# Low-part operand of the gated linear-attention state update: staging buffers and full-height correction matmul in `comp_kv` / `scan_k`

A Trainium2 kernel in Tile, reviewed for correctness before it was run.

## The reference

~~~python
import math
import jax, jax.numpy as jnp
from jax import lax
import numpy as np
D_MODEL = 1024
BATCH = 1
SEQ = 2048
DEPTH = 1
CHUNK = 64
N_MIXERS = 4
EPS = 1e-6
GLA_HEADS = 4
GLA_DK = (D_MODEL // 2) // GLA_HEADS
GLA_DV = D_MODEL // GLA_HEADS
GLA_GATE_RANK = 16
GLA_TAU = 16.0
GLA_IN = 2 * GLA_HEADS * GLA_DK + 2 * GLA_HEADS * GLA_DV + GLA_GATE_RANK
POOL_WINDOWS = (2, 4, 8, 16)
POOL_GROUPS = len(POOL_WINDOWS)
POOL_GW = D_MODEL // POOL_GROUPS
SSD_DINNER = 2 * D_MODEL
SSD_HEADDIM = 64
SSD_HEADS = SSD_DINNER // SSD_HEADDIM
SSD_GROUPS = 4
SSD_HPG = SSD_HEADS // SSD_GROUPS
SSD_STATE = 128
SSD_CONV = 4
SSD_CONV_DIM = SSD_DINNER + 2 * SSD_GROUPS * SSD_STATE
SSD_IN = SSD_DINNER + SSD_CONV_DIM + SSD_HEADS
SB_HEADS = 16
SB_HEADDIM = D_MODEL // SB_HEADS
SB_QBLOCK = 128
FFN_DIM = 2816
FFN_CONV = 3
kernel_name = 'hybrid_chunk_causal_encoder'
def rms_normalize(x):
    xf = x.astype(jnp.float32)
    y = xf * lax.rsqrt(jnp.mean(xf * xf, axis=-1, keepdims=True) + EPS)
    return y.astype(x.dtype)
def rmsnorm(x, w):
    return rms_normalize(x) * w
def causal_dwconv(u, w, b):
    K = w.shape[0]
    L = u.shape[1]
    up = jnp.pad(u, ((0, 0), (K - 1, 0), (0, 0)))
    out = up[:, K - 1:K - 1 + L] * w[K - 1] + b
    for k in range(K - 1):
        out = out + up[:, k:k + L] * w[k]
    return out
def to_chunks(a):
    b_, l_ = a.shape[:2]
    return jnp.moveaxis(a.reshape(b_, l_ // CHUNK, CHUNK, *a.shape[2:]), 1, 0)
def from_chunks(a):
    a = jnp.moveaxis(a, 0, 1)
    return a.reshape(a.shape[0], a.shape[1] * a.shape[2], *a.shape[3:])
def gla_mixer(h, w_in, w_gate2, b_gate, norm_w, w_out):
    b_, l_, _ = h.shape
    hk, hv = GLA_HEADS * GLA_DK, GLA_HEADS * GLA_DV
    proj = h @ w_in
    q, k, v, r, glr = jnp.split(proj, [hk, 2 * hk, 2 * hk + hv, 2 * hk + 2 * hv], axis=-1)
    q = q.reshape(b_, l_, GLA_HEADS, GLA_DK).astype(jnp.float32) * (GLA_DK ** -0.5)
    k = k.reshape(b_, l_, GLA_HEADS, GLA_DK).astype(jnp.float32)
    v = v.reshape(b_, l_, GLA_HEADS, GLA_DV).astype(jnp.float32)
    log_a = jax.nn.log_sigmoid((glr @ w_gate2 + b_gate).astype(jnp.float32)) / GLA_TAU
    log_a = log_a.reshape(b_, l_, GLA_HEADS, GLA_DK)
    qc, kc, vc, lac = to_chunks(q), to_chunks(k), to_chunks(v), to_chunks(log_a)
    g = jnp.cumsum(lac, axis=2)
    g_end = g[:, :, -1]
    k_dec = kc * jnp.exp(g_end[:, :, None] - g)
    def body(state, inp):
        q_c, kd_c, v_c, ge_c = inp
        state = state * jnp.exp(ge_c)[..., None] + jnp.einsum('bshk,bshv->bhkv', kd_c, v_c)
        o = jnp.einsum('bqhk,bhkv->bqhv', q_c, state)
        return state, o
    s0 = jnp.zeros((b_, GLA_HEADS, GLA_DK, GLA_DV), jnp.float32)
    _, o = lax.scan(body, s0, (qc, k_dec, vc, g_end))
    o = rms_normalize(from_chunks(o)).reshape(b_, l_, hv) * norm_w
    o = o.astype(h.dtype) * jax.nn.silu(r)
    return o @ w_out
def pool_mixer(h, w_grp, b_grp, scale):
    b_, l_, d_ = h.shape
    hf = h.astype(jnp.float32)
    cs = jnp.concatenate([jnp.zeros((b_, 1, d_), jnp.float32), jnp.cumsum(hf, axis=1)], axis=1)
    t1 = jnp.arange(1, l_ + 1, dtype=jnp.float32)
    outs = []
    for gi, win in enumerate(POOL_WINDOWS):
        sl = slice(gi * POOL_GW, (gi + 1) * POOL_GW)
        c = cs[..., sl]
        lower = jnp.concatenate([jnp.zeros((b_, win - 1, POOL_GW), jnp.float32), c[:, :l_ + 1 - win]], axis=1)
        mean = (c[:, 1:] - lower) / jnp.minimum(t1, float(win))[None, :, None]
        dlt = (mean - hf[..., sl]).astype(h.dtype)
        outs.append(dlt @ w_grp[gi] + b_grp[gi])
    return jnp.concatenate(outs, axis=-1) * scale
def ssd_mixer(h, w_in, conv_w, conv_b, dt_bias, a_log, d_skip, norm_w, w_out):
    b_, l_, _ = h.shape
    G, HG, P, N = SSD_GROUPS, SSD_HPG, SSD_HEADDIM, SSD_STATE
    proj = h @ w_in
    z, xbc, dt = jnp.split(proj, [SSD_DINNER, SSD_DINNER + SSD_CONV_DIM], axis=-1)
    xbc = jax.nn.silu(causal_dwconv(xbc, conv_w, conv_b))
    xs, bm, cm = jnp.split(xbc, [SSD_DINNER, SSD_DINNER + G * N], axis=-1)
    xs = xs.reshape(b_, l_, G, HG, P)
    bm = bm.reshape(b_, l_, G, N)
    cm = cm.reshape(b_, l_, G, N)
    dt = jax.nn.softplus((dt + dt_bias).astype(jnp.float32)).reshape(b_, l_, G, HG)
    a_h = -jnp.exp(a_log.astype(jnp.float32)).reshape(G, HG)
    causal = jnp.tril(jnp.ones((CHUNK, CHUNK), bool))
    def body(state, inp):
        x_c, b_c, c_c, dt_c = inp
        acs = jnp.cumsum(dt_c * a_h, axis=1)
        seg = acs[:, :, None] - acs[:, None, :]
        lmat = jnp.exp(jnp.where(causal[None, :, :, None, None], seg, -jnp.inf))
        xdt = x_c * dt_c[..., None]
        cb = jnp.einsum('btgn,bsgn->btsg', c_c, b_c)
        y = jnp.einsum('btsg,btsgh,bsghp->btghp', cb, lmat, xdt)
        y = y + jnp.einsum('btgn,bghpn,btgh->btghp', c_c, state, jnp.exp(acs))
        decay_end = jnp.exp(acs[:, -1:] - acs)
        state = state * jnp.exp(acs[:, -1])[..., None, None] + jnp.einsum('bsgn,bsgh,bsghp->bghpn', b_c, decay_end, xdt)
        return state, y
    s0 = jnp.zeros((b_, G, HG, P, N), jnp.float32)
    _, ys = lax.scan(body, s0, (to_chunks(xs), to_chunks(bm), to_chunks(cm), to_chunks(dt)))
    y = from_chunks(ys) + d_skip.reshape(G, HG)[..., None] * xs
    y = y.reshape(b_, l_, SSD_DINNER) * jax.nn.silu(z)
    y = rms_normalize(y.reshape(b_, l_, G, SSD_DINNER // G)).reshape(b_, l_, SSD_DINNER) * norm_w
    return y.astype(h.dtype) @ w_out
def sb_mixer(h, w_qkv, w_out):
    b_, l_, _ = h.shape
    q, k, v = jnp.split(h @ w_qkv, 3, axis=-1)
    q = q.reshape(b_, l_, SB_HEADS, SB_HEADDIM).transpose(0, 2, 1, 3) * (SB_HEADDIM ** -0.5)
    k = k.reshape(b_, l_, SB_HEADS, SB_HEADDIM).transpose(0, 2, 1, 3)
    v = v.reshape(b_, l_, SB_HEADS, SB_HEADDIM).transpose(0, 2, 1, 3)
    nb = l_ // SB_QBLOCK
    qb = jnp.moveaxis(q.reshape(b_, SB_HEADS, nb, SB_QBLOCK, SB_HEADDIM), 2, 0)
    starts = jnp.arange(nb, dtype=jnp.int32) * SB_QBLOCK
    key_pos = jnp.arange(l_, dtype=jnp.int32)
    def block(inp):
        q_i, start = inp
        zt = jnp.einsum('bhqd,bhkd->bhqk', q_i, k).astype(jnp.float32)
        qpos = start + jnp.arange(SB_QBLOCK, dtype=jnp.int32)
        mask = key_pos[None, :] < qpos[:, None]
        log_1mb = jnp.where(mask, jax.nn.log_sigmoid(-zt), 0.0)
        rc = lax.cumsum(log_1mb, axis=3, reverse=True)
        surv = jnp.concatenate([rc[..., 1:], jnp.zeros_like(rc[..., :1])], axis=-1)
        att = jnp.where(mask, jnp.exp(jax.nn.log_sigmoid(zt) + surv), 0.0)
        return jnp.einsum('bhqk,bhkd->bhqd', att.astype(v.dtype), v)
    o = lax.map(block, (qb, starts))
    o = jnp.moveaxis(o, 0, 2).reshape(b_, SB_HEADS, l_, SB_HEADDIM)
    o = o.transpose(0, 2, 1, 3).reshape(b_, l_, D_MODEL)
    return o @ w_out
def conv_ffn(h, w_up, conv_w, conv_b, w_down):
    u = causal_dwconv(h @ w_up, conv_w, conv_b)
    g, val = jnp.split(u, 2, axis=-1)
    return (jax.nn.silu(g) * val) @ w_down
def setup_inputs(seed: int = 0) -> dict:
    key = jax.random.key(seed)
    ks = list(jax.random.split(key, 40))
    f32 = jnp.float32
    def nrm(i, shape, scale):
        return jax.random.normal(ks[i], shape, f32) * scale
    n_a = len(range(0, DEPTH, N_MIXERS))
    n_b = len(range(1, DEPTH, N_MIXERS))
    n_c = len(range(2, DEPTH, N_MIXERS))
    n_d = len(range(3, DEPTH, N_MIXERS))
    dt0 = jnp.exp(jax.random.uniform(ks[20], (n_c, SSD_HEADS), f32) * (math.log(0.1) - math.log(0.001)) + math.log(0.001))
    return {
        'x': nrm(0, (BATCH, SEQ, D_MODEL), 1.0),
        'mix_norm_w': 1.0 + nrm(1, (DEPTH, D_MODEL), 0.02),
        'ffn_norm_w': 1.0 + nrm(2, (DEPTH, D_MODEL), 0.02),
        'final_norm_w': 1.0 + nrm(3, (D_MODEL,), 0.02),
        'gla_w_in': nrm(4, (n_a, D_MODEL, GLA_IN), D_MODEL ** -0.5),
        'gla_w_gate2': nrm(5, (n_a, GLA_GATE_RANK, GLA_HEADS * GLA_DK), GLA_GATE_RANK ** -0.5),
        'gla_b_gate': nrm(6, (n_a, GLA_HEADS * GLA_DK), 0.1),
        'gla_norm_w': 1.0 + nrm(7, (n_a, GLA_HEADS * GLA_DV), 0.02),
        'gla_w_out': nrm(8, (n_a, GLA_HEADS * GLA_DV, D_MODEL), (GLA_HEADS * GLA_DV) ** -0.5),
        'pool_w': nrm(9, (n_b, POOL_GROUPS, POOL_GW, POOL_GW), POOL_GW ** -0.5),
        'pool_b': nrm(10, (n_b, POOL_GROUPS, POOL_GW), 0.02),
        'pool_scale': 1.0 + nrm(11, (n_b, D_MODEL), 0.02),
        'ssd_w_in': nrm(12, (n_c, D_MODEL, SSD_IN), D_MODEL ** -0.5),
        'ssd_conv_w': nrm(13, (n_c, SSD_CONV, SSD_CONV_DIM), SSD_CONV ** -0.5),
        'ssd_conv_b': nrm(14, (n_c, SSD_CONV_DIM), 0.02),
        'ssd_dt_bias': dt0 + jnp.log(-jnp.expm1(-dt0)),
        'ssd_a_log': jnp.log(jax.random.uniform(ks[15], (n_c, SSD_HEADS), f32, 1.0, 16.0)),
        'ssd_d': 1.0 + nrm(16, (n_c, SSD_HEADS), 0.02),
        'ssd_norm_w': 1.0 + nrm(17, (n_c, SSD_DINNER), 0.02),
        'ssd_w_out': nrm(18, (n_c, SSD_DINNER, D_MODEL), SSD_DINNER ** -0.5),
        'sb_w_qkv': nrm(19, (n_d, D_MODEL, 3 * D_MODEL), D_MODEL ** -0.5),
        'sb_w_out': nrm(21, (n_d, D_MODEL, D_MODEL), D_MODEL ** -0.5),
        'ffn_w_up': nrm(22, (DEPTH, D_MODEL, 2 * FFN_DIM), D_MODEL ** -0.5),
        'ffn_conv_w': nrm(23, (DEPTH, FFN_CONV, 2 * FFN_DIM), FFN_CONV ** -0.5),
        'ffn_conv_b': nrm(24, (DEPTH, 2 * FFN_DIM), 0.02),
        'ffn_w_down': nrm(25, (DEPTH, FFN_DIM, D_MODEL), FFN_DIM ** -0.5),
    }
def reference(x, mix_norm_w, ffn_norm_w, final_norm_w,
              gla_w_in, gla_w_gate2, gla_b_gate, gla_norm_w, gla_w_out,
              pool_w, pool_b, pool_scale,
              ssd_w_in, ssd_conv_w, ssd_conv_b, ssd_dt_bias, ssd_a_log, ssd_d, ssd_norm_w, ssd_w_out,
              sb_w_qkv, sb_w_out,
              ffn_w_up, ffn_conv_w, ffn_conv_b, ffn_w_down):
    for i in range(DEPTH):
        m, j = i % N_MIXERS, i // N_MIXERS
        h = rmsnorm(x, mix_norm_w[i])
        if m == 0:
            y = gla_mixer(h, gla_w_in[j], gla_w_gate2[j], gla_b_gate[j], gla_norm_w[j], gla_w_out[j])
        elif m == 1:
            y = pool_mixer(h, pool_w[j], pool_b[j], pool_scale[j])
        elif m == 2:
            y = ssd_mixer(h, ssd_w_in[j], ssd_conv_w[j], ssd_conv_b[j], ssd_dt_bias[j], ssd_a_log[j],
                          ssd_d[j], ssd_norm_w[j], ssd_w_out[j])
        else:
            y = sb_mixer(h, sb_w_qkv[j], sb_w_out[j])
        x = x + y.astype(x.dtype)
        h = rmsnorm(x, ffn_norm_w[i])
        x = x + conv_ffn(h, ffn_w_up[i], ffn_conv_w[i], ffn_conv_b[i], ffn_w_down[i]).astype(x.dtype)
    return rmsnorm(x, final_norm_w)
_drawn_inputs = setup_inputs
def setup_inputs(seed=0):
    import zlib
    import numpy as np
    out = dict(_drawn_inputs(seed))
    spreads = {}
    factors = {'ffn_norm_w': 4.098, 'final_norm_w': 3.001, 'gla_norm_w': 5.053, 'ffn_conv_b': 4.27}
    for name, (base, spread) in spreads.items():
        noise = np.random.default_rng([zlib.crc32(name.encode()), seed]).standard_normal(out[name].shape)
        drawn = base * np.exp(spread * noise) if base else spread * noise
        out[name] = __import__('jax').numpy.asarray(drawn.astype(out[name].dtype))
    for name, factor in factors.items():
        out[name] = (out[name] * factor).astype(out[name].dtype)
    return out
~~~

## The kernel before

This version passed the check below.

~~~python
import heapq
import itertools
from contextlib import ExitStack
import concourse.bass as bass
import concourse.tile as tile
from concourse import mybir
from concourse.masks import make_identity
from concourse._compat import with_exitstack
F32 = mybir.dt.float32
F32R = mybir.dt.float32r
BF16 = mybir.dt.bfloat16
AF = mybir.ActivationFunctionType
ALU = mybir.AluOpType
P = 128
EPS = 1e-6
def f32(ap):
    return ap.bitcast(F32)
@with_exitstack
def hybrid_kernel(
    ctx: ExitStack,
    tc: tile.TileContext,
    x: bass.AP,
    mix_norm_w: bass.AP,
    ffn_norm_w: bass.AP,
    final_norm_w: bass.AP,
    w_in: bass.AP,
    w_gate2: bass.AP,
    b_gate: bass.AP,
    gla_norm_w: bass.AP,
    w_out: bass.AP,
    w_up: bass.AP,
    conv_w: bass.AP,
    conv_b: bass.AP,
    w_down: bass.AP,
    out: bass.AP,
):
    nc = tc.nc
    x = x[0]
    out = out[0]
    w_in, w_gate2, gla_norm_w, w_out = w_in[0], w_gate2[0], gla_norm_w[0], w_out[0]
    w_up, conv_w, conv_b, w_down = w_up[0], conv_w[0], conv_b[0], w_down[0]
    S, D = x.shape
    F = w_down.shape[0]
    H, DK, DV, RANK = 4, 128, 256, 16
    CH = 64
    T = 512
    NB = S // T
    NT = T // P
    KT = D // P
    NF = F // P
    NCH = T // CH
    QSCALE = float(DK) ** -0.5
    ITAU = 1.0 / 16.0
    GRP = 2
    HEADS = [3, 0, 1, 2]
    HG = HEADS[0]
    WB = 24
    AB = 8
    RB = 3
    PACE = 1.4
    WX = 1
    DLY = 4.5
    NLY = 5.5
    TB1 = 11.0
    FD0 = 38
    FDS = 5.0
    KVA = 2
    ALY = 6.0
    TA0 = 1.5
    TB0 = 4.0
    TB2 = 2.5
    AF0 = 6
    cst = ctx.enter_context(tc.tile_pool(name="cst", bufs=1))
    hp = ctx.enter_context(tc.tile_pool(name="hp", bufs=1))
    wp = ctx.enter_context(tc.tile_pool(name="wp", bufs=1))
    sp = ctx.enter_context(tc.tile_pool(name="sp", bufs=1))
    ps = ctx.enter_context(tc.tile_pool(name="ps", bufs=4, space=bass.MemoryType.PSUM))
    def mm_ps(name):
        return ps.tile([P, 512], F32, tag="mm", name=name, bufs=4)
    def aux_ps(name):
        return ps.tile([P, 512], F32, tag="aux", name=name, bufs=4)
    ident = cst.tile([P, P], F32, name="ident")
    make_identity(nc, ident)
    neghalf = cst.tile([P, 1], F32, name="neghalf")
    nc.gpsimd.memset(neghalf, -0.5)
    later = cst.tile([P, P], F32R, name="later")
    IW = 2 * NCH - 2
    inchunk = cst.tile([P, IW], F32R, name="inchunk")
    def masks():
        later_f = sp.tile([P, 512], F32, tag="t2k", name="later_f", bufs=4)
        nc.gpsimd.memset(later_f[:, :P], 1.0)
        nc.gpsimd.affine_select(
            out=later_f[:, :P], in_=later_f[:, :P], compare_op=ALU.is_gt, fill=0.0,
            base=0, pattern=[[-1, P]], channel_multiplier=1,
        )
        nc.gpsimd.memset(later_f[CH:P, 0:CH], 0.0)
        nc.vector.tensor_copy(later, later_f[:, :P])
        ind_f = sp.tile([P, 512], F32, tag="t2k", name="ind_f", bufs=4)
        nc.gpsimd.memset(ind_f[:, :IW], 0.0)
        nc.gpsimd.memset(ind_f[0:CH, NCH - 2:NCH - 1], 1.0)
        nc.gpsimd.memset(ind_f[CH:P, NCH - 1:NCH], 1.0)
        nc.vector.tensor_copy(inchunk, ind_f[:, :IW])
    cw = cst.tile([P, 4, 2 * NF], F32, name="cw")
    nwT = cst.tile([P, KT], F32, name="nwT")
    def vectors():
        rows = sp.tile([P, 512], F32, tag="t2k", name="rows", bufs=4)
        for k in range(3):
            nc.sync.dma_start(rows[:2 * NF, k * P:(k + 1) * P], conv_w[k].rearrange("(f p) -> f p", p=P))
        nc.sync.dma_start(rows[:2 * NF, 3 * P:4 * P], conv_b.rearrange("(f p) -> f p", p=P))
        rows2 = sp.tile([P, 512], F32, tag="t2k", name="rows2", bufs=4)
        nc.sync.dma_start(rows2[:KT, :P], gla_norm_w.rearrange("(f p) -> f p", p=P))
        pt = aux_ps("pt_c")
        for k in range(4):
            nc.tensor.transpose(pt[:, k * 2 * NF:(k + 1) * 2 * NF], rows[:2 * NF, k * P:(k + 1) * P], ident[:2 * NF, :2 * NF])
        nc.vector.tensor_copy(cw.rearrange("p a b -> p (a b)"), pt[:, :8 * NF])
        pt = aux_ps("pt_n")
        nc.tensor.transpose(pt[:, :KT], rows2[:KT, :P], ident[:KT, :KT])
        nc.vector.tensor_copy(nwT, pt[:, :KT])
    w2s = cst.tile([P, 512], F32R, name="w2s")
    def gate_weights():
        w2raw = sp.tile([P, 512], F32, tag="t2k", name="w2raw", bufs=4)
        nc.gpsimd.memset(w2raw[32:64, :], 0.0)
        for i in range(3):
            nc.sync.dma_start(w2raw[i * RANK:(i + 1) * RANK, :], w_gate2)
        for i in range(2):
            nc.sync.dma_start(w2raw[64 + i:65 + i, :], b_gate)
        nc.vector.tensor_copy(w2s[0:66, :], w2raw[0:66, :])
        for r in (slice(32, 64), slice(64, 66)):
            nc.vector.tensor_sub(w2s[r, :], w2raw[r, :], f32(w2s[r, :]))
        nc.vector.tensor_copy(w2s[64:65, :], w2raw[64:65, :])
    state = [cst.tile([P, DV], F32, name=f"state{h}") for h in range(H)]
    halo = cst.tile([P, 2 * NF, 2], F32, name="halo")
    gstk = cst.tile([P, T], F32R, name="gstk")
    qhi = cst.tile([P, NT, 3 * CH], F32R, name="qhi")
    qlo = cst.tile([P, NT, 3 * CH], F32R, name="qlo")
    def fills():
        for h in range(H):
            nc.gpsimd.memset(state[h], 0.0)
        nc.gpsimd.memset(halo, 0.0)
        nc.gpsimd.memset(f32(gstk[32:64, :]), 0.0)
        nc.gpsimd.memset(f32(gstk[64:66, :]), 1.0)
        nc.gpsimd.memset(f32(qhi[:, :, CH:2 * CH]), 0.0)
        nc.gpsimd.memset(f32(qlo[:, :, CH:2 * CH]), 0.0)
    def split(hi, lo, src, scale=None):
        if scale is None:
            nc.scalar.copy(hi, src)
            nc.vector.tensor_sub(lo, src, f32(hi))
        else:
            nc.scalar.activation(hi, src, AF.Copy, scale=scale)
            nc.vector.scalar_tensor_tensor(lo, src, scale, f32(hi), op0=ALU.mult, op1=ALU.subtract)
    class Weights:
        def __init__(self):
            self.specs, self.raws, self.out = [], {}, {}
            self.emitted, self.loaded, self.freed, self.credit = 0, 0, 0, 0.0
            self.first, self.count = {}, {}
        def add(self, key, loads, width=512):
            self.first[key] = 2 * len(self.specs)
            self.count[key] = 2 * len(loads)
            for i, (ds, scales) in enumerate(loads):
                self.specs.append((f"{key}_{i}", ds, scales, width))
        def load(self):
            if self.loaded < len(self.specs):
                n, ds, _, _ = self.specs[self.loaded]
                raw = wp.tile([P, 2, 512], F32, tag="raw", name=f"raw_{n}", bufs=RB)
                for view, src in ds:
                    nc.sync.dma_start(view(raw), src)
                self.raws[self.loaded] = raw
                self.loaded += 1
        def emit(self):
            i = self.emitted
            n, _, scales, w = self.specs[i // 2]
            while self.loaded <= i // 2:
                self.load()
            raw = self.raws[i // 2]
            hi = wp.tile([P, 512], F32R, tag="w", name=f"wh_{n}_{i % 2}", bufs=WB)
            lo = wp.tile([P, 512], F32R, tag="w", name=f"wl_{n}_{i % 2}", bufs=WB)
            split(hi[:, :w], lo[:, :w], raw[:, i % 2, :w], None if scales is None else scales[i % 2])
            self.out[i] = (hi, lo)
            self.emitted += 1
            if i % 2 == 1:
                del self.raws[i // 2]
                while self.loaded < self.emitted // 2 + RB:
                    if self.loaded >= len(self.specs):
                        break
                    self.load()
        def get(self, key, j=None):
            f, n = self.first[key], self.count[key]
            j = n - 1 if j is None else j
            while self.emitted <= f + j:
                self.emit()
            return self.out[f + j]
        def free(self, n=1):
            self.freed += n
        def pace(self, us):
            self.credit = min(self.credit + us / PACE, 1.5)
            while self.credit >= 1 and self.emitted < 2 * len(self.specs) and 2 * (self.emitted - self.freed) + 2 + WX <= WB:
                self.credit -= 1
                self.emit()
    W = Weights()
    def rstd_of(src, n, name, junk=None):
        if junk is None:
            junk = sp.tile([P, 1024], BF16, tag="t2k", name=f"junk_{name}", bufs=4)
        ssq = sp.tile([P, 1], F32, tag="ssq", name=f"ssq_{name}", bufs=4)
        nc.scalar.activation(junk[:, :n], src, AF.Square, accum_out=ssq)
        var = sp.tile([P, 1], F32, tag="var", name=f"var_{name}", bufs=4)
        nc.vector.tensor_scalar(var, ssq, 1.0 / n, EPS, op0=ALU.mult, op1=ALU.add)
        rstd = sp.tile([P, 1], F32, tag="rstd", name=f"rstd_{name}", bufs=4)
        nc.gpsimd.tensor_tensor(rstd, var, neghalf, op=ALU.pow)
        return rstd
    def norm_weight(w, name):
        nw = sp.tile([P, D], F32, tag="nw", name=f"nw_{name}", bufs=1)
        nc.sync.dma_start(nw, w.partition_broadcast(P))
        return nw
    def transpose_split(src, hi, lo, tt, name):
        for g in range(KT // 4):
            pt = aux_ps(f"pt_{name}_{g}")
            for j in range(4):
                kt = 4 * g + j
                nc.tensor.transpose(pt[:, j * P:(j + 1) * P], src[:, kt * P:(kt + 1) * P], ident)
            pv = pt.rearrange("p (a b) -> p a b", b=P)
            sl = (slice(None), slice(4 * g, 4 * g + 4), slice(tt * P, (tt + 1) * P))
            split(hi[sl], lo[sl], pv)
        ready.add(name)
    seq = itertools.count()
    clock = {"now": 0.0, "busy": False}
    delayed = []
    def later_do(us, fn):
        heapq.heappush(delayed, (clock["now"] + us, next(seq), fn))
        if us <= 0:
            adv(0)
    def adv(us):
        clock["now"] += us
        if clock["busy"]:
            return
        clock["busy"] = True
        W.pace(us)
        while delayed and delayed[0][0] <= clock["now"]:
            heapq.heappop(delayed)[-1]()
        clock["busy"] = False
    ready = set()
    def need(*what):
        while not ready.issuperset(what):
            heapq.heappop(delayed)[-1]()
    def mm3(ps_ap, n, pairs, used=None):
        for i, ((ah, al), (bh, bl)) in enumerate(pairs):
            nc.tensor.matmul(ps_ap, ah, bl, start=(i == 0), stop=False)
            nc.tensor.matmul(ps_ap, al, bh, start=False, stop=False)
            nc.tensor.matmul(ps_ap, ah, bh, start=False, stop=(i == n - 1))
            if used is not None:
                used(i)
            adv(3 * 0.216 * ps_ap.free_size() / 512)
    def big(name):
        return hp.tile([P, KT, T], F32R, tag="big", name=name, bufs=4)
    def load_x(b, tt, tag="x"):
        xt = sp.tile([P, D], F32, tag=tag, name=f"{tag}_{b}_{tt}", bufs=2 if tag == "x" else NT)
        nc.sync.dma_start(xt, x[b * T + tt * P:b * T + (tt + 1) * P, :])
        return xt
    def phase_a(b, tt, hT, nw, xt, h, us):
        rstd = rstd_of(xt, D, f"a{b}_{tt}", h if h is not xt else None)
        nc.vector.scalar_tensor_tensor(h, xt, rstd, nw, op0=ALU.mult, op1=ALU.mult)
        later_do(us, lambda: transpose_split(h, hT[0], hT[1], tt, f"a{b}_{tt}"))
    gate = {}
    def gate_rows(b, tt, pr):
        gr = sp.tile([P, RANK], F32R, tag="gr", name=f"gr_{b}_{tt}", bufs=2)
        gs = sp.tile([P, 3, RANK], F32, tag="gs", name=f"gs_{b}_{tt}", bufs=2)
        g = pr[:, DV:DV + RANK]
        nc.scalar.copy(gr, g)
        nc.vector.tensor_copy(gs[:, 0, :], f32(gr))
        nc.vector.tensor_copy(gs[:, 2, :], f32(gr))
        nc.vector.tensor_sub(gs[:, 1, :], g, f32(gr))
        later_do(2.0, lambda: gate_x(b, tt, gs))
    def gate_x(b, tt, gs):
        if tt == 0:
            gate["pt"] = aux_ps(f"pt_g{b}")
        pt = gate["pt"]
        nc.tensor.transpose(pt[:3 * RANK, tt * P:(tt + 1) * P], gs.rearrange("p a b -> p (a b)"), ident)
        if tt == NT - 1:
            nc.scalar.copy(gstk[0:3 * RANK, :], pt[:3 * RANK, :])
            ready.add(f"g{b}")
    def phase_b2(b, t0, t1, t2):
        dec = sp.tile([P, H, NCH], F32, tag="dec", name=f"dec_{b}")
        E2 = [sp.tile([P, 2, H * DK], F32, tag="x", name=f"E_{b}_{i}", bufs=2) for i in range(NT // 2)]
        E = [E2[tt // 2][:, tt % 2, :] for tt in range(NT)]
        es, pzs, L, pges = [], [], [], []
        def softplus():
            need(f"g{b}")
            for tt in range(NT):
                pz = aux_ps(f"pz_{b}_{tt}")
                nc.tensor.matmul(pz, gstk[0:66, tt * P:(tt + 1) * P], w2s[0:66, :], start=True, stop=True)
                e = sp.tile([P, 512], F32, tag="t2k", name=f"e_{b}_{tt}", bufs=4)
                nc.scalar.activation(e, pz, AF.Abs)
                nc.scalar.activation(e, e, AF.Exp, scale=-1.0)
                es.append(e)
                pzs.append(pz)
            for tt in range(NT):
                nc.scalar.activation(es[tt], es[tt], AF.Ln, bias=1.0)
                nc.vector.scalar_tensor_tensor(es[tt], pzs[tt], 0.0, es[tt], op0=ALU.min, op1=ALU.subtract)
            for tt in range(2):
                halves(tt)
        def halves(tt):
            lh = hp.tile([P, T], F32R, tag="oa", name=f"lh_{b}_{tt}", bufs=AB)
            ll = hp.tile([P, T], F32R, tag="oa", name=f"ll_{b}_{tt}", bufs=AB)
            split(lh, ll, es[tt])
            L.append((lh, ll))
        def sums(tt):
            if tt + 2 < NT:
                halves(tt + 2)
            pd = mm_ps(f"pd_{b}_{tt}")
            for i in range(2):
                nc.tensor.matmul(pd, later, L[tt][1 - i], start=(i == 0), stop=(i == 1))
            if tt == 0:
                pges.append(aux_ps(f"pge_{b}"))
            ind = inchunk[:, NCH - 2 - 2 * tt:2 * NCH - 2 - 2 * tt]
            for i in range(2):
                nc.tensor.matmul(pges[0][:NCH, :], ind, L[tt][1 - i], start=(tt == 0 and i == 0), stop=(tt == NT - 1 and i == 1))
            nc.scalar.activation(E[tt], pd, AF.Exp, scale=ITAU)
        def ends():
            dc = sp.tile([P, 512], F32, tag="t2k", name=f"dc_{b}", bufs=4)
            nc.scalar.activation(dc[:NCH, :], pges[0][:NCH, :], AF.Exp, scale=ITAU)
            later_do(1.5, lambda: decs(dc))
        def decs(dc):
            pt = aux_ps(f"pdec_{b}")
            for h in range(H):
                nc.tensor.transpose(pt[:, h * NCH:(h + 1) * NCH], dc[:NCH, h * DK:(h + 1) * DK], ident[:NCH, :NCH])
            nc.vector.tensor_copy(dec.rearrange("p a b -> p (a b)"), pt[:, :H * NCH])
            for r in gate["raw"]:
                nc.scalar.activation(r, r, AF.Silu)
            gate["open"] = True
            ready.add(f"gates{b}")
        later_do(t0, softplus)
        for tt in range(NT):
            later_do(t0 + t1 + t2 * tt, lambda tt=tt: sums(tt))
        later_do(t0 + t1 + t2 * NT, ends)
        return E, dec
    wv = w_in.rearrange("(kt p) c -> p kt c", p=P)
    OQ, OK_, OV, OR = 0, H * DK, 2 * H * DK, 2 * H * DK + H * DV
    wov = w_out.rearrange("(vt p) c -> p vt c", p=P)
    wuv = w_up.rearrange("(kt p) c -> p kt c", p=P)
    def part(a, b, w):
        return lambda raw: raw[:, :, a:b] if w is None else raw.rearrange("p a b -> p (a b)").rearrange("p (a b) -> p a b", b=w)[:, a:b, :]
    def add_r(b, h):
        c = OR + h * DV
        if h == HG:
            W.add(f"r{b}_{h}", [([(part(0, DV + RANK, None), wv[:, 2 * g:2 * g + 2, c:c + DV + RANK])], None) for g in range(KT // 2)], DV + RANK)
            return
        W.add(f"r{b}_{h}", [([(part(0, 4, DV), wv[:, 4 * g:4 * g + 4, c:c + DV])], None) for g in range(KT // 4)])
    def add_qkv(b, h):
        cols = ((OQ + h * DK, 0, DK), (OK_ + h * DK, DK, 2 * DK), (OV + h * DV, 2 * DK, 2 * DK + DV))
        W.add(f"q{b}_{h}", [
            ([(part(o, e, None), wv[:, 2 * g:2 * g + 2, c:c + e - o]) for c, o, e in cols], None) for g in range(KT // 2)
        ])
    def add_o(b, dh):
        W.add(f"o{b}_{dh}", [
            (
                [(part(0, 512, None), wov[:, 2 * g:2 * g + 2, dh * 512:(dh + 1) * 512])],
                [nwT[:, 2 * g + j:2 * g + j + 1] for j in range(2)],
            ) for g in range(KT // 2)
        ])
    def add_u(b, f):
        W.add(f"u{b}_{f}", [([(part(0, KT, P), wuv[:, :, c * P:(c + 1) * P])], None) for c in (f, NF + f)])
    def add_d(b, f):
        W.add(f"d{b}_{f}", [([(part(0, 512, None), w_down[f * P:(f + 1) * P, :].rearrange("p (a c) -> p a c", a=2))], None)])
    def w_r(b, h, kt):
        if h == HG:
            hi, lo = W.get(f"r{b}_{h}", kt)
            return hi[:, :DV + RANK], lo[:, :DV + RANK]
        hi, lo = W.get(f"r{b}_{h}", kt // 2)
        o = (kt % 2) * DV
        return hi[:, o:o + DV], lo[:, o:o + DV]
    def w_q(b, h, kt, a, e):
        hi, lo = W.get(f"q{b}_{h}", kt)
        return hi[:, a:e], lo[:, a:e]
    def w_u(b, f, i, kt):
        hi, lo = W.get(f"u{b}_{f}", 2 * i + kt // 4)
        o = (kt % 4) * P
        return hi[:, o:o + P], lo[:, o:o + P]
    def hs(hT, kt, sl):
        return hT[0][:, kt, sl], hT[1][:, kt, sl]
    def comp_r_tile(b, h, hT, tt, rs):
        pr = mm_ps(f"pr_{b}_{h}_{tt}")
        ts = slice(tt * P, (tt + 1) * P)
        need(f"a{b}_{tt}")
        n = DV + (RANK if h == HG else 0)
        every = 1 if h == HG else 2
        mm3(pr[:, :n], KT, ((hs(hT, kt, ts), w_r(b, h, kt)) for kt in range(KT)), lambda i: W.free() if tt == NT - 1 and (i + 1) % every == 0 else None)
        if h == HG:
            gate_rows(b, tt, pr)
        r = sp.tile([P, DV], F32, tag="rs", name=f"rs_{b}_{h}_{tt}", bufs=4)
        if not gate["open"]:
            nc.scalar.copy(r, pr[:, :DV])
            gate["raw"].append(r)
        else:
            nc.scalar.activation(r, pr[:, :DV], AF.Silu)
        rs.append(r)
    def comp_q(b, h, hT):
        pq = mm_ps(f"pq_{b}_{h}")
        mm3(pq, KT, ((w_q(b, h, kt, 0, DK), hs(hT, kt, slice(0, T))) for kt in range(KT)))
        pv = pq.rearrange("p (a c s) -> p a c s", c=2, s=CH)
        for c in range(2):
            sl = (slice(None), slice(None), slice(2 * c * CH, (2 * c + 1) * CH))
            nc.scalar.activation(qhi[sl], pv[:, :, c, :], AF.Copy, scale=QSCALE)
            nc.vector.scalar_tensor_tensor(qlo[sl], pv[:, :, c, :], QSCALE, f32(qhi[sl]), op0=ALU.mult, op1=ALU.subtract)
    def comp_kv(b, h, hT, E, dec, rs, oT):
        N = DK + DV
        pps = []
        def product(tt):
            pp = mm_ps(f"pkv_{b}_{h}_{tt}")
            ts = slice(tt * P, (tt + 1) * P)
            mm3(pp[:, :N], KT, ((hs(hT, kt, ts), w_q(b, h, kt, DK, 512)) for kt in range(KT)), lambda i: W.free() if tt == NT - 1 else None)
            pps.append(pp)
        ahead = KVA if h == HG and b == 0 else 1
        for tt in range(NT):
            n = f"{b}_{h}_{tt}"
            while len(pps) < max(ahead, tt + 1):
                product(len(pps))
            pp = pps[tt]
            need(f"gates{b}")
            kd = sp.tile([P, DK], F32, tag="kd", name=f"kd_{n}", bufs=2)
            nc.vector.tensor_mul(kd, pp[:, :DK], E[tt][:, h * DK:(h + 1) * DK])
            kk = sp.tile([P, 2, DK], F32R, tag="kk", name=f"kk_{n}", bufs=2)
            vv = sp.tile([P, 2, DV], F32R, tag="vv", name=f"vv_{n}", bufs=2)
            vl = sp.tile([P, DV], F32R, tag="vl", name=f"vl_{n}", bufs=2)
            for c in range(2):
                own, oth = slice(c * CH, (c + 1) * CH), slice((1 - c) * CH, (2 - c) * CH)
                nc.scalar.copy(kk[own, c, :], kd[own, :])
                nc.vector.tensor_sub(kk[oth, c, :], kd[own, :], f32(kk[own, c, :]))
                nc.scalar.copy(vv[own, c, :], pp[own, DK:N])
                nc.scalar.copy(vv[oth, c, :], pp[own, DK:N])
                nc.vector.tensor_sub(vl[own, :], pp[own, DK:N], f32(vv[own, c, :]))
            later_do(DLY, lambda tt=tt, n=n, kk=kk, vv=vv, vl=vl: scan_k(b, h, tt, n, kk, vv, vl, dec, rs, oT))
    def scan_k(b, h, tt, n, kk, vv, vl, dec, rs, oT):
        S_ = []
        for c in range(2):
            pk = aux_ps(f"pk_{n}_{c}")
            r = slice(c * CH, (c + 1) * CH)
            nc.tensor.matmul(pk[:, :DV], kk[r, c, :], vl[r, :], start=True, stop=False)
            nc.tensor.matmul(pk[:, :DV], kk[:, c, :], vv[:, c, :], start=False, stop=True)
            adv(0.216)
            ci = 2 * tt + c
            nc.vector.scalar_tensor_tensor(state[h], state[h], dec[:, h, ci:ci + 1], pk[:, :DV], op0=ALU.mult, op1=ALU.add)
            sh = sp.tile([P, DV], F32R, tag="sh", name=f"sh_{n}_{c}", bufs=3)
            sl = sp.tile([P, DV], F32R, tag="sl", name=f"sl_{n}_{c}", bufs=3)
            split(sh, sl, state[h])
            S_.append((sh, sl))
        later_do(DLY, lambda: scan_o(b, h, tt, n, S_, rs, oT))
    def scan_o(b, h, tt, n, S_, rs, oT):
        po = aux_ps(f"po_{n}")
        pairs = [((qhi[:, tt, c * CH:c * CH + P], qlo[:, tt, c * CH:c * CH + P]), S_[c]) for c in range(2)]
        mm3(po[:, :DV], 2, pairs)
        og = sp.tile([P, DV], F32, tag="og", name=f"og_{n}", bufs=2)
        rstd = rstd_of(po[:, :DV], DV, f"o{n}", og)
        nc.vector.scalar_tensor_tensor(og, po[:, :DV], rstd, rs[tt], op0=ALU.mult, op1=ALU.mult)
        later_do(DLY, lambda: scan_x(b, h, tt, n, og, oT))
    def scan_x(b, h, tt, n, og, oT):
        pt = aux_ps(f"px_{n}")
        for j in range(2):
            nc.tensor.transpose(pt[:, j * P:(j + 1) * P], og[:, j * P:(j + 1) * P], ident)
        sl = (slice(None), slice(2 * h, 2 * h + 2), slice(tt * P, (tt + 1) * P))
        split(oT[0][sl], oT[1][sl], pt[:, :DV].rearrange("p (a b) -> p a b", b=P))
        ready.add(f"x{n}")
    def phase_d(b, oT):
        h2T = (big(f"h2Th_{b}"), big(f"h2Tl_{b}"))
        nw = norm_weight(ffn_norm_w, f"ffn{b}")
        x1 = []
        for dh in range(2):
            for tt in range(NT):
                n = f"{b}_{dh}_{tt}"
                if dh == 0:
                    x1.append(load_x(b, tt, "x1") if b > 0 else x0[tt])
                py = mm_ps(f"py_{n}")
                need(*(f"x{b}_{h}_{tt}" for h in range(H)))
                ts = slice(tt * P, (tt + 1) * P)
                mm3(py, KT, (((oT[0][:, vt, ts], oT[1][:, vt, ts]), W.get(f"o{b}_{dh}", vt)) for vt in range(KT)), lambda i, tt=tt: W.free() if tt == NT - 1 else None)
                sl = slice(dh * 512, (dh + 1) * 512)
                nc.vector.tensor_add(x1[tt][:, sl], x1[tt][:, sl], py)
                if dh == 1:
                    h2 = sp.tile([P, D], F32, tag="x", name=f"h2_{b}_{tt}", bufs=2)
                    rstd = rstd_of(x1[tt], D, f"d{b}_{tt}", h2)
                    nc.vector.scalar_tensor_tensor(h2, x1[tt], rstd, nw, op0=ALU.mult, op1=ALU.mult)
                    later_do(NLY, lambda tt=tt, h2=h2: transpose_split(h2, h2T[0], h2T[1], tt, f"d{b}_{tt}"))
        return x1, h2T
    def comp_u(b, fs, h2T, parts=1, evacs=1):
        n, work, out_ = T // parts, {}, {}
        for f in fs:
            pus = [mm_ps(f"pu_{b}_{c}") for c in (f, NF + f)]
            aT = (hp.tile([P, T], F32R, tag="oa", name=f"ah_{b}_{f}", bufs=AB), hp.tile([P, T], F32R, tag="oa", name=f"al_{b}_{f}", bufs=AB))
            us = [sp.tile([P, T + 2], F32, tag="u", name=f"u_{b}_{c}", bufs=2) for c in (f, NF + f)]
            ts_ = [sp.tile([P, T], F32, tag="t2k", name=f"t_{b}_{c}", bufs=4) for c in (f, NF + f)]
            work[f], out_[f] = (pus, us, ts_, aT), aT
        for p in range(parts):
            need(*(f"d{b}_{tt}" for tt in range(p * NT // parts, (p + 1) * NT // parts)))
            for f in fs:
                for i in range(2):
                    ts = slice(p * n, (p + 1) * n)
                    mm3(work[f][0][i][:, ts], KT, ((w_u(b, f, i, kt), hs(h2T, kt, ts)) for kt in range(KT)), lambda j, p=p: W.free() if p == parts - 1 and j % 4 == 3 else None)
                if (p + 1) * evacs % parts == 0:
                    e = (p + 1) * evacs // parts - 1
                    conv(b, f, *work[f], e * T // evacs, (e + 1) * T // evacs)
        return out_
    def conv(b, f, pus, us, ts_, aT, a, e):
        for i, c in enumerate((f, NF + f)):
            pu, u, t = pus[i], us[i], ts_[i]
            if a == 0:
                nc.gpsimd.tensor_copy(u[:, 0:2], halo[:, c, :])
            nc.scalar.copy(u[:, 2 + a:2 + e], pu[:, a:e])
            nc.scalar.activation(t[:, a:e], pu[:, a:e], AF.Identity, scale=cw[:, 2, c:c + 1], bias=cw[:, 3, c:c + 1])
            if e == T:
                nc.gpsimd.tensor_copy(halo[:, c, :], u[:, T:T + 2])
            for k in range(2):
                nc.vector.scalar_tensor_tensor(t[:, a:e], u[:, k + a:k + e], cw[:, k, c:c + 1], t[:, a:e], op0=ALU.mult, op1=ALU.add)
            if i == 0:
                nc.scalar.activation(t[:, a:e], t[:, a:e], AF.Silu)
        g, v = ts_[0][:, a:e], ts_[1][:, a:e]
        nc.vector.tensor_mul(g, g, v)
        split(aT[0][:, a:e], aT[1][:, a:e], g)
    def comp_d(b, fs, aT, x1, bank=aux_ps):
        for tt in range(NT):
            for dh in range(2):
                py = bank(f"pd_{b}_{fs[0]}_{dh}_{tt}")
                ts = slice(tt * P, (tt + 1) * P)
                mm3(py, len(fs), (((aT[f][0][:, ts], aT[f][1][:, ts]), W.get(f"d{b}_{f}", dh)) for f in fs), lambda i, tt=tt: W.free() if tt == NT - 1 else None)
                sl = slice(dh * 512, (dh + 1) * 512)
                nc.vector.tensor_add(x1[tt][:, sl], x1[tt][:, sl], py)
    def final_tile(b, tt, x1, nw):
        n = 2 if b + 1 == NB and tt + 1 == NT else 1
        sls = [slice(i * D // n, (i + 1) * D // n) for i in range(n)]
        x = x1[tt]
        junk = sp.tile([P, 1024], BF16, tag="t2k", name=f"junk_{b}_{tt}", bufs=4)
        ssq = sp.tile([P, 2], F32, tag="ssq2", name=f"ssqf_{b}_{tt}", bufs=2)
        for i, sl in enumerate(sls):
            nc.scalar.activation(junk[:, sl], x[:, sl], AF.Square, accum_out=ssq[:, i:i + 1])
        var = sp.tile([P, 1], F32, tag="var", name=f"varf_{b}_{tt}", bufs=4)
        if n == 2:
            nc.vector.tensor_add(ssq[:, 0:1], ssq[:, 0:1], ssq[:, 1:2])
        nc.vector.tensor_scalar(var, ssq[:, 0:1], 1.0 / D, EPS, op0=ALU.mult, op1=ALU.add)
        rstd = sp.tile([P, 1], F32, tag="rstd", name=f"rstdf_{b}_{tt}", bufs=4)
        nc.gpsimd.tensor_tensor(rstd, var, neghalf, op=ALU.pow)
        for sl in sls:
            nc.vector.scalar_tensor_tensor(x[:, sl], x[:, sl], rstd, nw[:, sl], op0=ALU.mult, op1=ALU.mult)
            nc.scalar.dma_start(out[b * T + tt * P:b * T + (tt + 1) * P, sl], x[:, sl])
    groups = [list(range(i, min(i + GRP, NF))) for i in range(0, NF, GRP)]
    for b in range(NB):
        for h in HEADS:
            if h != HG or b == 0:
                add_r(b, h)
            if h == HG and b > 0:
                for d in groups[-1]:
                    add_d(b - 1, d)
            add_qkv(b, h)
        for dh in range(2):
            add_o(b, dh)
        add_u(b, 0)
        for g, fs in enumerate(groups):
            for f in fs:
                if f + 1 < NF:
                    add_u(b, f + 1)
                if f == fs[0] and g > 0:
                    for d in groups[g - 1]:
                        add_d(b, d)
        if b + 1 < NB:
            add_r(b + 1, HG)
        else:
            for d in groups[-1]:
                add_d(b, d)
    x0 = [load_x(0, 0, "x1")]
    nw = norm_weight(mix_norm_w, "mix0")
    x0.append(load_x(0, 1, "x1"))
    W.load()
    W.load()
    x0 += [load_x(0, tt, "x1") for tt in range(2, NT)]
    W.load()
    gate.update(open=False, raw=[])
    hT = (big("hTh_0"), big("hTl_0"))
    rs = []
    for tt in range(NT):
        if tt == 1:
            gate_weights()
            masks()
            fills()
        h = sp.tile([P, D], F32, tag="x", name=f"h_0_{tt}", bufs=2)
        phase_a(0, tt, hT, nw, x0[tt], h, 0)
        if tt > 0:
            comp_r_tile(0, HG, hT, tt - 1, rs)
    comp_r_tile(0, HG, hT, NT - 1, rs)
    vectors()
    E, dec = phase_b2(0, TA0, TB1, 2.5)
    for b in range(NB):
        oT = (big(f"oTh_{b}"), big(f"oTl_{b}"))
        for h in HEADS:
            if h != HG:
                rs = []
            for tt in range(len(rs), NT):
                comp_r_tile(b, h, hT, tt, rs)
            comp_q(b, h, hT)
            comp_kv(b, h, hT, E, dec, rs, oT)
        x1, h2T = phase_d(b, oT)
        pend = None
        for g, fs in enumerate(groups):
            aT = {}
            for f in fs:
                if f not in aT:
                    if f == 0:
                        aT.update(comp_u(b, fs, h2T, 2))
                    elif b + 1 == NB and f + 1 == NF:
                        aT.update(comp_u(b, [f], h2T, 2, 2))
                    else:
                        aT.update(comp_u(b, [f], h2T))
                if b + 1 < NB and NF - AF0 <= f < NF - AF0 + 4:
                    tt = f - (NF - AF0)
                    if tt == 0:
                        hT = (big(f"hTh_{b + 1}"), big(f"hTl_{b + 1}"))
                        nw = norm_weight(mix_norm_w, f"mix{b + 1}")
                    xt = load_x(b + 1, tt)
                    phase_a(b + 1, tt, hT, nw, xt, xt, ALY)
                if f == fs[0] and pend is not None:
                    comp_d(b, *pend, x1)
            pend = (fs, aT)
        if b + 1 < NB:
            gate.update(open=False, raw=[])
            rs = []
            for tt in range(NT):
                comp_r_tile(b + 1, HG, hT, tt, rs)
            E, dec = phase_b2(b + 1, TB0, TB1, TB2)
        comp_d(b, *pend, x1, mm_ps)
        nw = norm_weight(final_norm_w, f"fin{b}")
        for tt in range(NT):
            later_do((FD0 + FDS * tt) if b + 1 < NB else 0, lambda b=b, tt=tt, x1=x1, nw=nw: final_tile(b, tt, x1, nw))
_INS = [
    "x", "mix_norm_w", "ffn_norm_w", "final_norm_w",
    "gla_w_in", "gla_w_gate2", "gla_b_gate", "gla_norm_w", "gla_w_out",
    "ffn_w_up", "ffn_conv_w", "ffn_conv_b", "ffn_w_down",
]
_OUTS = [((1, 2048, 1024), "float32")]
def kernel(**inputs):
    import numpy as _np
    import concourse.bacc as _bacc
    import concourse.tile as _tile
    from concourse import mybir as _mybir
    from concourse.bass_utils import run_bass_kernel_spmd as _run
    nc = _bacc.Bacc("TRN2", target_bir_lowering=False, num_devices=1, dynamic_dma_scratch_size=1024)
    arrays, args = {}, []
    for name in _INS:
        a = _np.ascontiguousarray(inputs[name])
        arrays[f"in_{name}_dram"] = a
        args.append(nc.dram_tensor(f"in_{name}_dram", a.shape, _mybir.dt.from_np(a.dtype), kind="ExternalInput").ap())
    for i, (shape, dtype) in enumerate(_OUTS):
        dt = _mybir.dt.from_np(_np.dtype(dtype))
        args.append(nc.dram_tensor(f"out_{i}_dram", shape, dt, kind="ExternalOutput").ap())
    with _tile.TileContext(nc) as tc:
        hybrid_kernel(tc, *args)
    r = _run(nc, [arrays], core_ids=[0])
    got = tuple(r.results[0][f"out_{i}_dram"] for i in range(len(_OUTS)))
    return got[0]
~~~

## The change

The correction matmul that multiplies the keys' high part by the values' low part used only 64 contraction rows. The change gives it all 128 rows, like its neighbour, by keeping the low part in `[P, 2, DV]` buffers whose other half is zero, so the extra rows contribute nothing. The zero halves are written once in `fills()`. Two persistent buffers `vlz` are therefore alternated by tile parity in place of the two rotating `vl` slots.

~~~diff
--- before.py
+++ after.py
@@ -132,9 +132,13 @@
     halo = cst.tile([P, 2 * NF, 2], F32, name="halo")
     gstk = cst.tile([P, T], F32R, name="gstk")
     qhi = cst.tile([P, NT, 3 * CH], F32R, name="qhi")
     qlo = cst.tile([P, NT, 3 * CH], F32R, name="qlo")
+    vlz = [cst.tile([P, 2, DV], F32R, name=f"vlz{i}") for i in range(2)]
     def fills():
+        for t in vlz:
+            nc.gpsimd.memset(f32(t[CH:P, 0, :]), 0.0)
+            nc.gpsimd.memset(f32(t[0:CH, 1, :]), 0.0)
         for h in range(H):
             nc.gpsimd.memset(state[h], 0.0)
         nc.gpsimd.memset(halo, 0.0)
         nc.gpsimd.memset(f32(gstk[32:64, :]), 0.0)
@@ -418,23 +422,22 @@
             kd = sp.tile([P, DK], F32, tag="kd", name=f"kd_{n}", bufs=2)
             nc.vector.tensor_mul(kd, pp[:, :DK], E[tt][:, h * DK:(h + 1) * DK])
             kk = sp.tile([P, 2, DK], F32R, tag="kk", name=f"kk_{n}", bufs=2)
             vv = sp.tile([P, 2, DV], F32R, tag="vv", name=f"vv_{n}", bufs=2)
-            vl = sp.tile([P, DV], F32R, tag="vl", name=f"vl_{n}", bufs=2)
+            vl = vlz[tt % 2]
             for c in range(2):
                 own, oth = slice(c * CH, (c + 1) * CH), slice((1 - c) * CH, (2 - c) * CH)
                 nc.scalar.copy(kk[own, c, :], kd[own, :])
                 nc.vector.tensor_sub(kk[oth, c, :], kd[own, :], f32(kk[own, c, :]))
                 nc.scalar.copy(vv[own, c, :], pp[own, DK:N])
                 nc.scalar.copy(vv[oth, c, :], pp[own, DK:N])
-                nc.vector.tensor_sub(vl[own, :], pp[own, DK:N], f32(vv[own, c, :]))
+                nc.vector.tensor_sub(vl[own, c, :], pp[own, DK:N], f32(vv[own, c, :]))
             later_do(DLY, lambda tt=tt, n=n, kk=kk, vv=vv, vl=vl: scan_k(b, h, tt, n, kk, vv, vl, dec, rs, oT))
     def scan_k(b, h, tt, n, kk, vv, vl, dec, rs, oT):
         S_ = []
         for c in range(2):
             pk = aux_ps(f"pk_{n}_{c}")
-            r = slice(c * CH, (c + 1) * CH)
-            nc.tensor.matmul(pk[:, :DV], kk[r, c, :], vl[r, :], start=True, stop=False)
+            nc.tensor.matmul(pk[:, :DV], kk[:, c, :], vl[:, c, :], start=True, stop=False)
             nc.tensor.matmul(pk[:, :DV], kk[:, c, :], vv[:, c, :], start=False, stop=True)
             adv(0.216)
             ci = 2 * tt + c
             nc.vector.scalar_tensor_tensor(state[h], state[h], dec[:, h, ci:ci + 1], pk[:, :DV], op0=ALU.mult, op1=ALU.add)
~~~

## The check

The check is the build for the chip, then a run in the instruction-level simulator with its race detector on. The run must end, and the outputs must be finite and agree with the reference within bounds. The ways it can end:

A. it passes
B. a data race: two accesses to the same memory (SBUF, PSUM or DRAM) that nothing orders, a PSUM bank conflict among them
C. a semaphore race: a wait that different increments can meet, or an increment or clear that is not ordered with a wait and can change what the wait sees
D. deadlock or hang: instructions wait on each other for ever, whether the build finds the cycle, the simulator stops, or the run times out
E. NaN or inf turns up in an output or on the way
F. wrong values: finite, but they differ from the reference by more than the check allows
G. a read of memory that was never written or still holds another tile's data, or an access out of bounds
H. the build refuses the kernel: no space, an operand or instruction that the hardware rules do not allow, or a check of the builder such as low-precision accumulation
I. the chip stops the program with an error

## The review, before the run

**Algebra.** `kk[:, c, :]` holds the high part in the `own` rows and the low part in the `oth` rows. `vlz[c half]` is zero in the `oth` rows: `t[CH:P, 0, :]` for c=0 and `t[0:CH, 1, :]` for c=1. The product is still hi(k)·lo(v). Both factors are finite, so no NaN arises.

**Initialisation.** `fills()` runs at tt == 1 of the first phase A, before any `scan_k`. The own halves are rewritten for every tile. No unwritten bytes are read. Memset through `f32(...)` on an F32R tile is the pattern already used for `qhi`.

**Space.** `vlz` adds 4 KiB per partition and the dropped `vl` tag returns 2 KiB. The total is about 225.6 kB per partition. The limit is 224 KiB (229,376 B), less what appears to be a 1 KiB DMA scratch. It is tight but fits.

**PSUM.** `pk` has one group per bank, with start on the first matmul and stop on the second. This is unchanged.

**Reuse of `vlz[tt % 2]` (least trusted).** The old `vl` was a fresh tile per tt, so a late reader always named its own data. Now tt and tt+2 name the same tile, and dependencies follow the order in which the code issues instructions. `scan_k(tt)` must therefore be issued before the writes of tt+2. It is deferred by `later_do(DLY, ...)` with DLY = 4.5.

- One `product` advances the clock by 8 × 3 × 0.216 × 384/512 = 3.888.
- With `ahead = 1`, two products separate tt from tt+2. That is 7.776 > 4.5, so `scan_k(tt)` is issued inside product(tt+2). This is safe.
- Between heads, `comp_r_tile` and `comp_q` add more than 4.5. This is safe.
- At b == 0, h == HG, `ahead = KVA = 2`. At tt=0 both product(0) and product(1) are issued, then the tile 0 writes at time t. At tt=1 no product is due, so the tile 1 writes also fall at t. At tt=2 only product(2) runs, and the clock reaches t + 3.888 < t + 4.5.
- `need("gates0")` was already satisfied at tt=0 and pops nothing more. The heap holds only `scan_k(0)` and `scan_k(1)`, and neither has run. The tile 2 write of `vlz[0]` is therefore issued before `scan_k(0)` reads `vlz[0]`.

**What follows.**

1. The first matmul of `scan_k(0)` now depends on tile 2's `tensor_sub(vl[own, c, :], pp..., f32(vv[own, c, :]))`.
2. That instruction reads `vv_2`. Tag `vv` has `bufs=2`, both held by `vv_0` and `vv_1`.
3. `vv_0` is released only after the matmuls of `scan_k(0)`, which closes a cycle.
4. The other way out is `vv_1`, freed by `scan_k(1)`, whose `vlz[1]` data is ready. But its `pk` shares tag `aux` with the `pk` of `scan_k(0)`, and tiles of one tag are first written in code order. So `scan_k(1)` cannot start before the blocked matmul.

Every path to a free `vv` slot leads back to `scan_k(0)`. The old version issued in the same order but had no cycle, because `vl_0` was a separate tile and `scan_k(0)` needed only tile 0 data.

If the scheduler did let `scan_k(1)` go first, the build would finish. Tile 0 would then use tile 2's low parts, a small finite error in one head's early state.

**Races.** Tile orders accesses to the persistent tile and generates the semaphores. No manual semaphore exists. No unordered pair is visible.

Chances: A 7%, B 2%, C 1%, D 69%, E 1%, F 14%, G 2%, H 4%, I 0%.

Forecast: D

## The result

The version deadlocked.

~~~text
DeadlockException: Deadlock detected!
Tile u_0_1_2802 (needed by I-3098, InstTensorCopy from kernel.py::507) is waiting for a slot of tag 'u' of pool 'sp' (bufs=2); all of that tag's slots are held by u_0_0_2794, u_0_22_2795.
Tile nw_mix1_5088 (needed by I-5089, InstDMACopy from kernel.py::216) is waiting for a slot of tag 'nw' of pool 'sp' (bufs=1); all of that tag's slots are held by nw_ffn0_2355.
Tile x1_1_0_8075 (needed by I-8076, InstDMACopy from kernel.py::260) is waiting for a slot of tag 'x1' of pool 'sp' (bufs=4); all of that tag's slots are held by x1_0_0_92, x1_0_1_96, x1_0_2_102, x1_0_3_104.
Tile kk_0_3_2_712 (needed by I-714, InstTensorCopy from kernel.py::429) is waiting for a slot of tag 'kk' of pool 'sp' (bufs=2); all of that tag's slots are held by kk_0_3_0_659, kk_0_3_1_673.
Tile vv_0_3_2_713 (needed by I-716, InstTensorCopy from kernel.py::431) is waiting for a slot of tag 'vv' of pool 'sp' (bufs=2); all of that tag's slots are held by vv_0_3_0_660, vv_0_3_1_674.
Tile rs_0_0_0_896 (needed by I-897, InstActivation from kernel.py::397) is waiting for a slot of tag 'rs' of pool 'sp' (bufs=4); all of that tag's slots are held by rs_0_3_0_265, rs_0_3_1_334, rs_0_3_2_394, rs_0_3_3_444.
Tile wh_r0_1_0_0_1051 (needed by I-1053, InstTensorCopy from kernel.py::150) is waiting for a slot of tag 'w' of pool 'wp' (bufs=24); all of that tag's slots are held by wh_q0_0_0_0_774, wh_q0_0_0_1_787, wh_q0_0_1_0_835, wh_q0_0_1_1_881, wh_q0_0_2_0_902, wh_q0_0_2_1_957, wh_q0_0_3_0_983, wh_q0_0_3_1_1034, wh_r0_0_0_0_539, wh_r0_0_0_1_554, wh_r0_0_1_0_571, wh_r0_0_1_1_728, wl_q0_0_0_0_775, wl_q0_0_0_1_788, wl_q0_0_1_0_836, wl_q0_0_1_1_882, wl_q0_0_2_0_903, wl_q0_0_2_1_958, wl_q0_0_3_0_984, wl_q0_0_3_1_1035, wl_r0_0_0_0_540, wl_r0_0_0_1_555, wl_r0_0_1_0_572, wl_r0_0_1_1_729.
Tile raw_q0_1_1_1074 (needed by I-1075, InstDMACopy from kernel.py::170) is waiting for a slot of tag 'raw' of pool 'wp' (bufs=3); all of that tag's slots are held by raw_q0_1_0_1038, raw_r0_1_0_885, raw_r0_1_1_961.
Tile pr_0_0_2_976 (needed by I-977, InstMatmult from kernel.py::250) is waiting for a slot of tag 'mm' of pool 'ps' (bufs=4); all of that tag's slots are held by pkv_0_3_2_685, pkv_0_3_3_724, pr_0_0_0_831, pr_0_0_1_898.
If the tiles on a line above must be live at the same time, raise bufs= for their tag or give some of them another tag.
  line 652, in kernel: with _tile.TileContext(nc) as tc:
~~~

## The repair

A later version passed the same check. Against the failing version:

~~~diff
--- before.py
+++ after.py
@@ -133,11 +133,7 @@
     gstk = cst.tile([P, T], F32R, name="gstk")
     qhi = cst.tile([P, NT, 3 * CH], F32R, name="qhi")
     qlo = cst.tile([P, NT, 3 * CH], F32R, name="qlo")
-    vlz = [cst.tile([P, 2, DV], F32R, name=f"vlz{i}") for i in range(2)]
     def fills():
-        for t in vlz:
-            nc.gpsimd.memset(f32(t[CH:P, 0, :]), 0.0)
-            nc.gpsimd.memset(f32(t[0:CH, 1, :]), 0.0)
         for h in range(H):
             nc.gpsimd.memset(state[h], 0.0)
         nc.gpsimd.memset(halo, 0.0)
@@ -423,9 +419,10 @@
             nc.vector.tensor_mul(kd, pp[:, :DK], E[tt][:, h * DK:(h + 1) * DK])
             kk = sp.tile([P, 2, DK], F32R, tag="kk", name=f"kk_{n}", bufs=2)
             vv = sp.tile([P, 2, DV], F32R, tag="vv", name=f"vv_{n}", bufs=2)
-            vl = vlz[tt % 2]
+            vl = sp.tile([P, 2, DV], F32R, tag="vl", name=f"vl_{n}", bufs=2)
             for c in range(2):
                 own, oth = slice(c * CH, (c + 1) * CH), slice((1 - c) * CH, (2 - c) * CH)
+                nc.gpsimd.memset(f32(vl[oth, c, :]), 0.0)
                 nc.scalar.copy(kk[own, c, :], kd[own, :])
                 nc.vector.tensor_sub(kk[oth, c, :], kd[own, :], f32(kk[own, c, :]))
                 nc.scalar.copy(vv[own, c, :], pp[own, DK:N])
~~~

## Which parts matter

Each of these was run through the same check:

- only the part of the repair at lines 426 to 429 (from `vl = vlz[tt % 2]`) of the failing version: was refused by the build ("ValueError: Not enough space for pool "sp" with 64.125 kb per partition, max_allocated=0 in MemoryType.SB. There was 62.6875 kb per partition left /   Pool allocated at kernel.py:76 /   line 654, in kernel: hybrid_kernel(tc, *args)")

## Why

The fault is `vl = vlz[tt % 2]`, combined with the look-ahead that `ahead = KVA if h == HG and b == 0 else 1` gives one head in one block. Tiles 0 and 2 now write the same persistent buffer, and the deferred reader of tile 0 is issued after the writer of tile 2.

**Code order (b = 0, h = HG = 3).**

- At tt = 0, product(0) and product(1) are both issued. Then `need(f"gates{b}")` is satisfied and tile 0's `kk`, `vv` and `vlz[0]` writes follow. `scan_k(0)` is set for t + 4.5 (`DLY = 4.5`).
- At tt = 1 no product is due. Tile 1 is written and `scan_k(1)` is also set for t + 4.5.
- At tt = 2 product(2) advances the clock by 8 × 3 × 0.216 × 384/512 = 3.888. That is short of 4.5, so no scan runs. Tile 2's writes to `kk_2`, `vv_2` and `vlz[0]` are issued.
- At tt = 3, inside product(3), the clock passes t + 4.5. Only now are `scan_k(0)` and `scan_k(1)` issued.

**The cycle.** `scan_k(0)`'s first matmul reads `vl[:, c, :]`, which is `vlz[0]`. Its latest writer in code order is tile 2's `tensor_sub(vl[own, c, :], ...)`, so the matmul waits for it. That subtraction reads `vv_2`, which needs a slot. The slots are held by the earlier `vv_0` and `vv_1`, and `vv_0` is released only after `scan_k(0)`'s matmuls.

The tool shows this end: `vv_0_3_2_713` waits on `vv_0_3_0_660, vv_0_3_1_674`, and tag `kk` shows the same. `scan_k(1)` could free the other slots, but its `pk` comes after `scan_k(0)`'s `pk` in tag `aux`, and tiles of one tag are first written in code order. The remaining lines of the message (`mm`, `rs`, `w`, `raw`, `x1`, `nw`, `u`) are work queued behind the scan.

The version before had the same issue order. There `vl_0` was a separate tile, so `scan_k(0)` needed only tile 0's data.

**The repair.** The line `vl = sp.tile([P, 2, DV], F32R, tag="vl", ...)` makes each trip's low part its own tile again. `vl_2` may wait for `vl_0`, but `scan_k(0)` no longer waits for tile 2, so the cycle is gone. This is a cure: it also binds tile 0's matmul to tile 0's values again. The full-height matmul stays.

`nc.gpsimd.memset(f32(vl[oth, c, :]), 0.0)` is needed because a fresh tile has unwritten halves and the matmul reads all 128 rows. Leaving it out was not run.

Removing `vlz` and its memsets does not touch the cycle. It is needed for space. With only lines 426 to 429 repaired, the build refused: "sp" needs 64.125 kb and 62.6875 kb were left. Dropping `vlz` returns 4 kb.

**Not settled.** The message lists slot waits, not the data dependence through `vlz`, nor the order in `aux`; both come from the code and Tile's rules. The partial run stopped at space, so it does not show by itself that the new tile ends the deadlock. `KVA = 1` with `vlz` kept would issue `scan_k(0)` during product(2) and should also break the cycle (not run).

## On a chip

The build finds the deadlock, so no program reaches a chip. The code order is wrong regardless: executed as issued, `scan_k(0)` would multiply tile 0's keys by tile 2's low parts, a finite error. This rests on the code alone; nothing shown ran it.

## The review in hindsight

The review was right. The deciding step was putting the deferred reader and the reusing writer on one clock: "At tt=2 only product(2) runs, and the clock reaches t + 3.888 < t + 4.5." It took the look-ahead case apart from `ahead = 1`, where two products give 7.776 and the order is safe.

It then followed the reversed order into the slots (`vv_2` behind `vv_0`) and closed the second exit through `scan_k(1)` by the order of `pk` in tag `aux`. Without that step, wrong values would have been as likely a forecast.

It named only tag `vv`, and the tool also shows `kk` stuck, with `kk_0_3_2_712` waiting on `kk_0_3_0_659, kk_0_3_1_673`. By the code, tile 2's write to `vlz[0]` reads `vv_2` and not `kk_2`, so `kk` is held up by the cycle rather than a link of it, and naming `vv` was right. Its space estimate agrees with the later run: without the 4 kb of the new `vl` tag, "sp" needs 60.125 kb of the 62.6875 kb left.

## What to carry to other kernels

When a rotating tile is replaced by a persistent buffer picked by parity, the reader no longer names its own trip's data; it gets the last write issued before it. Where the reader is deferred by a software clock, compute for every look-ahead setting whether it is issued before the next write of the same buffer; the first block or head may differ, as here. If it is not, the reader is bound to a later trip's data, which is a wrong value even where the build succeeds; and if the later writer can get its slots only from that reader, the build deadlocks. Check space for the old and new buffers together when repairing only part.
